# A change to a kernel

A Trainium2 kernel in Tile. Each change is traced through the code before it is run; then its result is given, and at the end why.

## The inputs

From the reference program:

~~~python
D_MODEL = 1024
BATCH = 1
SEQ = 128
DEPTH = 2
DEC_BATCH = 1
DEC_SEQ = 512
PAST_LEN = 128
GRID_W = 64
N_MIXERS = 2
N_A_LAYERS = (DEPTH + 1) // 2
N_B_LAYERS = DEPTH // 2
EXPAND = 2
E_WIDTH = EXPAND * D_MODEL
CHUNK_A = 128
G_A = 8
H_B = 8
D_K = 128
D_V = E_WIDTH // H_B
KW = H_B * D_K
VW = H_B * D_V
CONV_K = 5
CHUNK_B = 64
B_IN_WIDTH = 2 * KW + 2 * VW + 4 * H_B
DEEPNORM_ALPHA = (2.0 * DEPTH) ** 0.25
DEEPNORM_BETA = (8.0 * DEPTH) ** -0.25
LN_EPS = 1e-6
POS_BASE = 10000.0
kernel_name = "hybrid_gmlp_deltanet_diffusion_step"
_first_inputs = setup_inputs
_narrow_inputs = setup_inputs
~~~

The reference program's inputs, by name, type and shape:

~~~text
x_prompt: float32 [1, 128, 1024]
x_sample: float32 [1, 512, 1024]
state_delta: float32 [1, 1, 2, 8, 128, 256]
c: float32 [1, 1024]
c_ctx: float32 [1024]
w_ada: float32 [2, 1024, 3072]
b_ada: float32 [2, 3072]
ln_g: float32 [2, 1024]
ln_b: float32 [2, 1024]
a_w_in: float32 [1, 1024, 6144]
a_ln_g: float32 [1, 2048]
a_ln_b: float32 [1, 2048]
a_w_s: float32 [1, 8, 128, 128]
a_b_s: float32 [1, 8, 128]
a_w_out: float32 [1, 2048, 1024]
b_w_in: float32 [1, 1024, 6176]
b_conv_w: float32 [1, 5, 4096]
b_A_log: float32 [1, 2, 8]
b_dt_bias: float32 [1, 2, 8]
b_norm_g: float32 [1, 256]
b_w_out: float32 [1, 2048, 1024]
~~~

## The kernel

This version passes the check below. Parts that the changes do not touch are left out, as marked.

~~~python
import contextlib
import math
import concourse.bass as bass
import concourse.tile as tile
from concourse import mybir
F32 = mybir.dt.float32
F32R = mybir.dt.float32r
F16 = mybir.dt.float16
AF = mybir.ActivationFunctionType
ALU = mybir.AluOpType
PSUM = bass.MemoryType.PSUM
P = 128
D = 1024
E = 2048
KC = D // P
EC = E // P
NPR = 128
NSA = 512
NT = NPR + NSA
TT = NT // P
HALF = NT // 2
H = 8
DV = 256
CONV = 5
PADN = NT + 2
LN_EPS = 1e-6
ALPHA = (2.0 * 2) ** 0.25
GA = 0.7978845608028654
GB = 0.044715
LV = 7
COUNT = {"pp": 2, "pt": 2, "px": 1, "ps": 3}
WHERE = ("pp", "pp", "pt", "pt", "ps"), ("px", "ps", "ps", "pp", "pp", "pt")
ZLAG = 1
RAWS = 3
HIS = 2
MANUAL = False
NDUM = 1
TUB, U16B, OB, YB, EVLAG = 6, 9, 8, 6, 1
AB = 2
KVB, UQB = 3, 3
SCAN = (0.0, 1.0)
PROMPT = (0, 1)
CONV_AT, CONV_LEN, POST_AT, POST_LEN, NORM_AT, GATE_AT, GATE_STEP = 1.0, 1.0, 2.0, 1.0, 0.0, 2.0, 0.5
ORDER, CAT, CSTEP, CLEN = (0, 1, 2, 3, 4), 0.0, 0.1, 0.6
EXB = 1
TAP0 = 1
EARLY = 2
TAIL, LEFT = 8, 704
TAILA, LOA = 4, (0, 1)
LOB = (1,), (1,)
YLO = (1,)
NFIRST, AHEAD0, XAHEAD, GSQ = 10, 10, 4, 3
GATES = (-1.9, -1.05)
GACT = 0
FILL_LO = (1, 1)
NSPLIT = 4
SPLIT_AT = (1, 1)
def f32(ap):
    return ap.bitcast(F32)
def two(ap):
    return ap.rearrange("p (a b) -> p a b", a=2)
def tok(c):
    s = 0 if c == 0 else 2 + c * P
    return slice(s, s + P)
SLOTS = (("z", -1, 4), ("z", -1, 5), ("head", 2, 0), ("head", 2, 1), ("head", 2, 2), ("head", 2, 3))
PIECES = {"scan": 40, "chunk": 35, "norm_o": 4, "gate_z": 4, "conv": 8, "post_k": 12, "post_q": 6, "post_v": 5, "gates": 32, "residual": 7}
def stages():
    n = len(SLOTS)
    parts = []
    for w in range(-2, H + 1):
        at = lambda d: 0 <= w + d < H
        add = lambda f, arg, t0, t1, k=None: parts.append((f, arg, k or PIECES[f], w + t0, w + t1))
        slots = SLOTS
        if w == H - 2:
            slots = tuple(("z", d, q) for d in (-1, 0, 1) for q in (4, 5))
        elif w > H - 2:
            slots = ()
        for i, (kind, d, q) in enumerate(slots):
            if at(d):
                add("project_" + kind, (w + d, q), i / n, (i + 1) / n, 17)
                if kind == "head":
                    add("conv", (w + d, q), (i + CONV_AT) / n, (i + CONV_AT + CONV_LEN) / n)
                    add(("post_k", "post_q", "post_v", "post_v")[q], (w + d, q), (i + POST_AT) / n,
                        (i + POST_AT + POST_LEN) / n)
        if w == -2:
            add("gates", (), GATES[0] + 2, GATES[1] + 2)
        if w == -1:
            for i in range(TT):
                add("residual", (i,), i / TT, (i + 1) / TT)
        if at(0):
            add("scan", (w,), *SCAN)
        if at(1):
            for i, c in enumerate(ORDER):
                add("chunk", (w + 1, c), CAT + i * CSTEP, CAT + i * CSTEP + CLEN)
        if at(-1):
            add("norm_o", (w - 1,), NORM_AT / n, (NORM_AT + 1) / n)
            for j in range(2):
                add("gate_z", (w - 1, 4 + j), (GATE_AT + GATE_STEP * j) / n, (GATE_AT + 0.5 + GATE_STEP * j) / n)
    return parts
def turns(parts):
    return [i for _, i in sorted((f + (k + 0.5) / n * (t - f), i) for i, (_, _, n, f, t) in enumerate(parts)
                                 for k in range(n))]
class Stream:
    def __init__(self, k, pool, raws, his, lo_engines):
        self.k, self.pool, self.raws, self.his = k, pool, raws, his
        self.lo_engines = lo_engines
        self.items, self.raw, self.parts, self.size, self.at = [], [], [], [], 0
        self.first, self.ahead, self.late = [], raws, {}
        self.split_ahead = his
    def add(self, ap, split=True):
        self.items.append((ap, split))
    def load_to(self, last):
        k, nc = self.k, self.k.nc
        while len(self.raw) < min(last, len(self.items)):
            ap, split = self.items[len(self.raw)]
            size = 1
            for d in ap.shape[1:]:
                size *= d
            if len(self.raw) < len(self.first):
                w = self.first[len(self.raw)]
            else:
                w = k.t(self.pool, [P, D], F32, "wraw", bufs=self.raws)
            dst = w[:, 0:size]
# ... lines 124 to 129 left out
    def split_to(self, last):
        for i in range(max(0, self.at - 1), min(last, len(self.raw))):
            if self.items[i][1] and self.parts[i] is None:
                for _ in self.pieces(i, 1):
                    pass
# ... lines 135 to 142 left out
        self.parts[i] = hl
# ... lines 144 to 149 left out
    def take(self, n=1, lazy=False):
        self.load_to(self.at + self.ahead)
        self.split_to(self.at + (n if lazy else self.split_ahead))
        out = [self.parts[i] or self.raw[i] for i in range(self.at, self.at + n)]
        self.at += n
        return out[0] if n == 1 else out
class Places:
    def __init__(self, **kw):
        self.__dict__.update(kw)
class Trunk:
    def __init__(self, tc, a, o, dbg=None):
        self.tc, self.nc, self.a, self.o = tc, tc.nc, a, o
        self.dbg = dbg
        self.n = 0
    def name(self, s):
        self.n += 1
        return f"{s}_{self.n}"
    def t(self, pool, shape, dt, tag, bufs=None):
        kw = {} if bufs is None else {"bufs": bufs}
        return pool.tile(shape, dt, tag=tag, name=self.name(tag), **kw)
    def pool(self, name, bufs=1, **kw):
        return self.tc.tile_pool(name=name, bufs=bufs, reuse_waits="tile", **kw)
    def dram(self, shape, name):
        return self.tc.dram_tile(shape, F32, name=self.name(name))
    def split(self, hi, lo, src, e_lo=None):
        self.nc.scalar.copy(hi, src)
        (e_lo or self.nc.vector).tensor_tensor(lo, src, f32(hi), op=ALU.subtract)
    def mm3(self, out, l_hi, l_lo, r_hi, r_lo, start, stop):
        mm = self.nc.tensor.matmul
        mm(out, l_hi, r_hi, start=start, stop=False)
        mm(out, l_lo, r_hi, start=False, stop=False)
        mm(out, l_hi, r_lo, start=False, stop=stop)
    def transpose(self, out, src, ident):
        self.nc.tensor.transpose(out, src, ident)
    def rstd(self, sp, var, eps, n=1):
        nc = self.nc
        ve = self.t(sp, [P, n], F32, f"ve{n}")
        nc.vector.tensor_scalar(ve, var, eps, None, op0=ALU.add)
        r = self.t(sp, [P, n], F32, f"rs{n}")
        nc.gpsimd.tensor_tensor(r, ve, self.mhalf[:, 0:n], op=ALU.pow)
        return r
    def gelu2(self, sp, dst, u, n):
        nc = self.nc
        sq = self.t(sp, [P, 512], F32, "gsq", bufs=GSQ)[:, 0:n]
        nc.scalar.activation(sq, u, AF.Square)
        nc.gpsimd.tensor_scalar(sq, sq, GB, 1.0, op0=ALU.mult, op1=ALU.add)
        nc.vector.tensor_tensor(sq, u, sq, op=ALU.mult)
        nc.scalar.activation(sq, sq, AF.Tanh, scale=GA)
        nc.vector.scalar_tensor_tensor(dst, sq, 1.0, u, op0=ALU.add, op1=ALU.mult)
    def constants(self, cp, keep):
        nc, a, t = self.nc, self.a, self.t
        load = nc.sync.dma_start
# ... lines 202 to 224 left out
    def late_constants(self, cp):
        nc, a, t = self.nc, self.a, self.t
        self.ident = t(cp, [P, P], F32, "ident")
        nc.sync.dma_start(self.ident, a["ident"])
        self.gate_d = [self.dram([2, D], "gate") for _ in range(2)]
        self.n1 = [self.dram([P, D], "n1") for _ in range(TT)]
        self.x1 = [self.dram([P, D], "x1") for _ in range(TT)]
    def mod_block(self, sp, pp):
        nc, t = self.nc, self.t
        ps = t(pp, [P, 512], F32, "pmod")
        wa = self.ws.take(2)
        for i in range(2):
            w = wa[i].rearrange("p (k n) -> p k n", k=4)
            for j in range(4):
                nc.tensor.matmul(ps[32 * j : 32 * j + 32, 0:256], self.sil[:, 4 * i + j, :], w[:, j, :],
                                 start=(i == 0), stop=(i == 1), tile_position=(0, 32 * j))
        m = t(sp, [P, 256], F32, "modsb")
        nc.scalar.copy(m, ps[:, 0:256])
        return m
    def mod_shift_scale(self, sp, pp, layer, kc):
        nc = self.nc
        m = self.mod_block(sp, pp)
        pt = self.t(pp, [P, 512], F32, "pmod")
        for s in range(2):
            nc.tensor.matmul(pt[:, 2 * s : 2 * s + 2], m[:, s * P : (s + 1) * P], self.sel2, start=True, stop=True)
        for s in range(2):
            nc.vector.tensor_scalar(self.st[:, layer, kc, s, :], pt[:, 2 * s : 2 * s + 2],
                                    self.b_ada1[:, layer, kc, s : s + 1], None, op0=ALU.add)
    def mod_gate(self, sp, pp, layer, blk):
        nc, t = self.nc, self.t
        m = self.mod_block(sp, pp)
        pg = t(pp, [P, 512], F32, "pmod")
        nc.tensor.matmul(pg[0:2, 0:256], self.sel2, m, start=True, stop=True)
        g = t(sp, [2, 256], F32, "grow")
        cols = slice(blk * 256, (blk + 1) * 256)
        b = t(sp, [2, 256], F32, "gb")
        nc.sync.dma_start(b, self.a["b_adag"][layer : layer + 1, cols].broadcast_to([2, 256]))
        nc.vector.tensor_tensor(g, pg[0:2, 0:256], b, op=ALU.add)
        nc.sync.dma_start(self.gate_d[layer][:, cols], g)
# ... lines 264 to 383 left out
    def out_phase(self, layer, o):
        nc, t = self.nc, self.t
        rt = [t(o.pc, [P, D], F32, f"r{i}") for i in range(TT)]
        gates = [t(o.pc, [P, 2, 512], F32, f"gate{hf}") for hf in range(2)]
# ... lines 388 to 393 left out
        for hf in range(2):
            if layer:
                self.ws.lo_engines = [(nc.gpsimd, nc.vector)[i] for i in LOB[hf]]
            pt = [[(slice(512 // n * j, 512 // n * (j + 1)), o.acc(hf, i + j)) for j in range(n)]
                  for i in range(TT) for n in (1 + hf * (i == TT - 1),)]
            def mms(i, kc, ys, w, part):
                sl = slice(i * P, (i + 1) * P)
                for cols, p in part:
                    self.mm3(p[:, 0 : cols.stop - cols.start], ys[0][:, sl], ys[1][:, sl],
                             w[0][:, kc % 2, cols], w[1][:, kc % 2, cols], kc == 0, kc == EC - 1)
            def done(i, cols, p):
                n = cols.stop - cols.start
                at = hf * 512 + cols.start
                res = rt[i][:, at : at + n]
                tmp = t(o.ps, [P, 512], F32, "otmp", bufs=2)[:, 0:n]
                nc.vector.tensor_tensor(tmp, p[:, 0:n], gates[hf][:, min(i, 1), cols], op=ALU.mult)
                if layer == 0:
                    nc.vector.scalar_tensor_tensor(res, res, ALPHA, tmp, op0=ALU.mult, op1=ALU.add)
                else:
                    (nc.vector if hf else nc.gpsimd).tensor_tensor(res, res, tmp, op=ALU.add)
                if hf:
                    count(i, at, n)
            def count(i, at, n):
                for k in range(at, at + n, 256):
                    nc.vector.bn_stats(stats[:, i, k // 256, :], rt[i][:, k : k + 256])
# ... lines 419 to 448 left out
    def shift(self, sp, mean, r):
        nm = self.t(sp, [P, 1], F32, "onm", bufs=2)
        self.nc.vector.scalar_tensor_tensor(nm, mean, -1.0, r, op0=ALU.mult, op1=ALU.mult)
        return nm
    def load_residual(self, o, layer, i, r):
        nc, a, t = self.nc, self.a, self.t
        if layer == 0:
            nc.sync.dma_start(r, a["x"][i * P : (i + 1) * P, :])
            if i > 0:
                p = t(o.ps, [P, D], F32, "pos", bufs=2)
                nc.sync.dma_start(p, a["pos"][(i - 1) * P : i * P, :])
                nc.gpsimd.tensor_tensor(r, r, p, op=ALU.add)
        else:
            nc.sync.dma_start(r, self.x1[i])
    def ln_rows(self, pool, layer, tag):
        nc, t = self.nc, self.t
        r = t(pool, [P, 2, D], F32, tag)
        nc.sync.dma_start(r, self.a["ln"][layer : layer + 1].broadcast_to([P, 2, D]))
        return r
    def out_a(self, y):
# ... lines 469 to 476 left out
        nc.vector.tensor_tensor(bs, bs, st[:, :, 0, :], op=ALU.add)
        with (self.pool("o_pa", 6, space=PSUM) as ppa, self.pool("o_pt", 2, space=PSUM) as pp,
              self.pool("o_y", 6) as py, self.pool("o_s", 2) as ps, self.pool("o_r", 1) as pc):
            o = Places(pc=pc, ps=ps, tail=TAILA)
            for i in range(1, TAILA // 2 - 1):
                self.ws.late[self.ws.at + EC - i] = lambda: [t(pc, [P, D], F32R, x, bufs=TAILA // 2 - 2)
                                                             for x in ("lhi", "llo")]
            o.acc = lambda hf, i: t(ppa, [P, 512], F32, "pacc")
            def get(hf, kc):
                hi, lo = (t(py, [P, NT], F32R, x) for x in ("yhi", "ylo"))
                self.split(hi, lo, y[:, kc, :])
                return hi, lo
            def finish(i, n, mean, r):
                nm = self.shift(ps, mean, r)
# ... lines 491 to 495 left out
                for q in range(2):
                    pt = t(pp, [P, 4, P], F32, "ptr")
                    ks = slice(4 * q, 4 * q + 4)
                    for j in range(4):
                        kc = 4 * q + j
                        self.transpose(pt[:, j, :], n[:, kc * P : (kc + 1) * P], self.ident)
                    for j in range(4):
                        kc = 4 * q + j
                        scale, bias = gs[:, kc, c : c + 1], bs[:, kc, c : c + 1]
                        if j % 2:
                            nc.vector.tensor_scalar(h[:, kc, :], pt[:, j, :], scale, bias, op0=ALU.mult, op1=ALU.add)
                        else:
                            nc.scalar.activation(h[:, kc, :], pt[:, j, :], AF.Identity, scale=scale, bias=bias)
                    self.split(self.hT_hi[:, ks, sl], self.hT_lo[:, ks, sl], h[:, ks, :], (nc.vector, nc.gpsimd)[LOA[q]])
            o.get, o.finish = get, finish
            self.out_phase(0, o)
    def layer_b(self):
        self.ws.ahead, self.ws.split_ahead = self.ws.raws, self.ws.his
        tc, nc, a, t, pool = self.tc, self.nc, self.a, self.t, self.pool
        self.ws.lo_engines = [nc.gpsimd] * FILL_LO[0] + [nc.vector] * FILL_LO[1]
        self.y_d = [self.dram([P, NT], "yd") for _ in range(EC)]
        self.e_d = self.dram([P, TT, H, P], "ed")
        self.kv_d = [self.dram([P, TT, P + DV], "kvd") for _ in range(H)]
        with contextlib.ExitStack() as banks, pool("b_c") as bc:
            self.banks = {kind: banks.enter_context(pool(f"b_{kind}", n, space=PSUM)) for kind, n in COUNT.items()}
            self.masks = t(bc, [P, 4, P], F32, "masks")
            nc.sync.dma_start(self.masks, a["masks"])
            self.wm = t(bc, [P, LV + 1, 2, P], F16, "wm")
            nc.sync.dma_start(self.wm, a["wm"])
            self.ones = t(bc, [P, 1], F32, "ones")
            nc.vector.memset(self.ones, 1.0)
            self.id16 = t(bc, [P, P], F16, "id16")
            nc.scalar.copy(self.id16, self.ident)
            self.convw = t(bc, [P, H, 4, CONV], F32, "convw")
            nc.sync.dma_start(self.convw, a["convw"])
            self.ngT = t(bc, [P, 2], F32, "ngT")
            nc.sync.dma_start(self.ngT, a["ngT"])
            nc.vector.tensor_scalar(self.ngT, self.ngT, 0.5, None, op0=ALU.mult)
            self.scal = t(bc, [P, 6, TT, H], F32, "scal")
            self.neg = t(bc, [P, 2, TT, H], F32, "neg")
            self.beta = t(bc, [P, TT, 2, H], F32, "beta")
            with pool("b_1", 1) as self.b1, pool("b_2", 2) as self.b2, contextlib.ExitStack() as self.last:
                self.bg = self.last.enter_context(pool("b_g", 1))
                self.lnb = self.ln_rows(self.bg, 0, "lnb0")
                nc.scalar.mul(self.lnb, self.lnb, ALPHA)
                self.xp = [t(self.b1, [P, NT + 6], F32, f"xp{i}") for i in range(2)]
                for x in self.xp:
                    nc.gpsimd.memset(x, 0.0)
                self.nxp = 0
                self.kq, self.ch, self.oo, self.ssq, self.acc, self.zz, self.f = {}, {}, {}, {}, {}, {}, {}
                with (tc.manual_schedule() if MANUAL else contextlib.nullcontext()):
                    parts = stages()
                    gens = [getattr(self, f)(*arg) for f, arg, *_ in parts]
                    count = [0] * len(gens)
                    for i in turns(parts):
                        count[i] += self.step(gens[i], parts[i]) is None
                    for i, g in enumerate(gens):
                        count[i] += sum(1 for _ in g)
                        want = count[i] + 1
                        if parts[i][2] != want:
                            print("PIECES", parts[i], want)
                self.last.close()
                self.out_b()
    def bank(self, kind, shape):
        return self.t(self.banks[kind], shape, F32, kind)
    def step(self, gen, part):
        return next(gen, 1)
    def residual(self, i):
        nc, t = self.nc, self.t
        for k in range(2):
            n = t(self.bg, [P, D // 2], F32, "rn", bufs=3)
            cols = slice(k * D // 2, (k + 1) * D // 2)
            nc.sync.dma_start(n, self.n1[i][:, cols])
            yield
            nc.vector.tensor_tensor(n, n, self.lnb[:, 0, cols], op=ALU.mult)
            yield
            nc.vector.tensor_tensor(n, n, self.lnb[:, 1, cols], op=ALU.add)
            nc.sync.dma_start(self.x1[i][:, cols], n)
            yield
    def gates(self):
        nc, a, t = self.nc, self.a, self.t
        sp = self.bg
# ... lines 578 to 580 left out
        for n in range(2):
            ps = self.bank("pp", [P, 512])
            for kc in range(KC):
                sl = slice(n * HALF, (n + 1) * HALF)
                self.mm3(ps[0:32, 0:HALF], w_hi[:, kc, :], w_lo[:, kc, :], self.hT_hi[:, kc, sl],
                         self.hT_lo[:, kc, sl], kc == 0, kc == KC - 1)
            nc.scalar.copy(abT[:, n * HALF : (n + 1) * HALF], ps[0:32, 0:HALF])
            yield
        pa = self.bank("pt", [P, TT, 2, 2 * H])
        for c in range(TT):
            self.transpose(pa[:, c], abT[:, c * P : (c + 1) * P], self.ident[0:32, 0:32])
        yield
        rows = t(sp, [P, 2, 2 * H], F32, "abrow")
        nc.sync.dma_start(rows, a["arow"].broadcast_to([P, 2, 2 * H]))
        bcast = lambda r: r[:, None, :].broadcast_to([P, TT, 2 * H])
        shape = [P, TT, 2 * H]
        x = t(sp, shape, F32, "gx")
        nc.vector.tensor_tensor(x, pa[:, :, 0, :], bcast(rows[:, 1]), op=ALU.add)
        bt = self.beta.rearrange("p c d h -> p c (d h)")
        nc.scalar.activation(bt, pa[:, :, 1, :], AF.Tanh, scale=0.5)
        nc.vector.tensor_scalar(bt, bt, 0.5, 0.5, op0=ALU.mult, op1=ALU.add)
# ... lines 602 to 608 left out
        nc.vector.tensor_tensor(e, e, d, op=ALU.mult)
        s2 = t(sp, shape, F32, "gs2")
        nc.vector.tensor_tensor(s2, e, e, op=ALU.mult)
        acc = t(sp, shape, F32, "gacc")
        nc.vector.tensor_scalar(acc, s2, 2.0 / 15.0, 2.0 / 13.0, op0=ALU.mult, op1=ALU.add)
        for k in (11, 9, 7, 5, 3, 1):
            nc.vector.tensor_tensor(acc, acc, s2, op=ALU.mult)
            nc.vector.tensor_scalar(acc, acc, 2.0 / k, None, op0=ALU.add)
        nc.vector.tensor_tensor(acc, acc, e, op=ALU.mult)
# ... lines 618 to 629 left out
        for q, (lhs, dr) in enumerate(((m[:, 2], 0), (m[:, 3], 1), (m[:, 0], 0), (m[:, 1], 1), (ones, 0), (ones, 1))):
# ... lines 631 to 677 left out
    def project_head(self, h, q):
        nc = self.nc
        xp = self.xp[self.nxp % 2]
        self.nxp += 1
        self.acc[h, q] = xp
        def evac(n, ps):
            if n == 0:
                nc.scalar.copy(xp[:, 2 : 2 + NPR], ps[:, 0:NPR])
                nc.scalar.copy(xp[:, 4 + NPR : 4 + HALF], ps[:, NPR:HALF])
            else:
                nc.scalar.copy(xp[:, 4 + HALF : 4 + NT], ps[:, 0:HALF])
        yield from self.project(evac)
    def conv(self, h, q):
        nc, t = self.nc, self.t
        xp = self.acc[h, q]
# ... lines 693 to 710 left out
    def gap(self, xp):
        self.nc.gpsimd.memset(xp[:, 2 + NPR : 4 + NPR], 0.0)
    def squares(self, s, xp, dst):
        nc = self.nc
        sq = xp[:, 2 : 2 + PADN]
        nc.scalar.activation(sq, s, AF.Square)
        yield
        for c in range(TT):
            nc.tensor.matmul(dst[:, c : c + 1], sq[:, tok(c)], self.ones, start=True, stop=True)
        self.gap(xp)
        yield
    def sumsq(self, src, dst):
        junk = self.t(self.b1, [P, 256], mybir.dt.bfloat16, "junk")
        n = src.shape[-1]
        self.nc.scalar.activation(junk[:, 0:n], src, AF.Square, accum_out=dst)
    def flip(self, src, c0):
        p = self.bank("px", [P, 4, P])
        n = TT - 1 if c0 else 1
        for c in range(n):
            self.transpose(p[:, c, :], src(c0 + c), self.ident)
        return p[:, 0:n, :]
    def post_k(self, h, q):
        nc, t = self.nc, self.t
        b1, b2 = self.b1, self.b2
        s, xp = self.acc[h, q]
        hi, lo = self.kq[h] = [t(b1, [P, TT, 2, P], F32R, x, bufs=3) for x in ("kqh", "kql")]
        kn = t(b1, [P, TT, P], F32, "nat")
        px = self.bank("px", [P, 4, P])
        yield from self.squares(s, xp, px[:, 1, 0:TT])
        self.transpose(px[:, 0, :], s[:, tok(0)], self.ident)
# ... lines 741 to 743 left out
        yield
        p = self.flip(lambda c: s[:, tok(c)], 1)
        yield
        nc.vector.tensor_tensor(kn[:, 1:TT, :], p, rk[:, 1:TT, None].broadcast_to([P, TT - 1, P]), op=ALU.mult)
        yield
        nc.sync.dma_start(self.kv_d[h][:, :, 0:P], kn)
        for c0 in (1, 0):
            p = self.flip(lambda c: kn[:, c, :], c0)
            yield
            sl = slice(c0, c0 + p.shape[1])
            nc.scalar.copy(hi[:, sl, 0, :], p)
            yield
            nc.vector.tensor_tensor(lo[:, sl, 0, :], p, f32(hi)[:, sl, 0, :], op=ALU.subtract)
            if c0:
                yield
    def post_q(self, h, q):
        nc, t = self.nc, self.t
        s, xp = self.acc[h, q]
        hi, lo = self.kq[h]
        ssq = self.ssq[h] = t(self.b1, [P, TT], F32, "ssq", bufs=5)
        px = self.bank("px", [P, 4, P])
        yield from self.squares(s, xp, px[:, 0, 0:TT])
        nc.vector.tensor_copy(ssq, px[:, 0, 0:TT])
        yield
        s4 = s[:, tok(1).start : tok(4).stop].rearrange("p (c n) -> p c n", c=4)
        self.split(hi[:, 1:TT, 1, :], lo[:, 1:TT, 1, :], s4, nc.gpsimd)
        yield
        self.split(hi[:, 0, 1, :], lo[:, 0, 1, :], s[:, tok(0)], nc.gpsimd)
        yield
    def post_v(self, h, q):
        nc, t = self.nc, self.t
        s, _ = self.acc[h, q]
        v = t(self.b1, [P, TT, P], F32, "nat")
        for c0 in (1, 0):
            p = self.flip(lambda c: s[:, tok(c)], c0)
            yield
            nc.scalar.mul(v[:, c0 : c0 + p.shape[1], :], p, 0.5)
            if c0:
                yield
        nc.sync.dma_start(self.kv_d[h][:, :, P * (q - 1) : P * q], v)
        yield
    def chunk(self, h, c):
        nc, a, t = self.nc, self.a, self.t
        b1, b2 = self.b1, self.b2
        m = self.masks
        hi, lo = self.kq[h]
        half = lambda: self.bank("pt", [P, 2, P])
        tu = lambda: t(b1, [P, 2, 2, P], F16, "TU", bufs=TUB)
        if c == ORDER[0]:
            self.ex = t(b1, [P, TT, P], F32, "ex", bufs=EXB)
            nc.sync.dma_start(self.ex, self.e_d[:, :, h, :])
            self.ch[h] = {}
        ex = self.ex[:, c, :]
        if True:
            pg = half()
            self.mm3(pg, hi[:, c, 0, :], lo[:, c, 0, :], hi[:, c], lo[:, c], True, True)
            yield
            g = t(b1, [P, P], F32, "ge", bufs=AB)
            nc.vector.tensor_tensor(g, pg[:, 0], ex, op=ALU.mult)
            pe = t(b1, [P, P], F32, "pe", bufs=U16B)
            nc.vector.tensor_tensor(pe, pg[:, 1], ex, op=ALU.mult)
            A = t(b1, [P, 2, P], F32, "A", bufs=AB)
            for d in range(2):
                nc.vector.scalar_tensor_tensor(A[:, d], g, self.beta[:, c, d, h : h + 1], m[:, 1 - d],
                                               op0=ALU.mult, op1=ALU.mult)
            A16 = t(b1, [P, 2, P], F16, "A16", bufs=5)
            nc.gpsimd.tensor_tensor(A16, A, self.ident[:, None, :].broadcast_to([P, 2, P]), op=ALU.add)
            L16 = t(b1, [P, 2, P], F16, "L16", bufs=5)
            nc.gpsimd.tensor_tensor(L16, A, A16, op=ALU.subtract)
            yield
            p = half()
            for d in range(2):
                nc.tensor.matmul(p[:, d], A16[:, d], self.id16, start=True, stop=True)
            yield
            x = tu()
            nc.vector.tensor_tensor(x[:, 0], p, self.wm[:, 0], op=ALU.mult)
            nc.gpsimd.tensor_tensor(x[:, 1], A16, self.wm[:, LV], op=ALU.mult)
            T, U = x[:, 0], x[:, 1]
            yield
            for l in range(1, LV):
                last = l == LV - 1
                p = half()
                for d in range(2):
                    nc.tensor.matmul(p[:, d], A16[:, d], T[:, d], start=True, stop=True)
                yield
                y = t(b1, [P, 2, P], F16, "Y", bufs=YB)
                nc.vector.tensor_tensor(y, p, self.wm[:, l], op=ALU.mult)
                yield
                p = self.bank("pt", [P, 2, 2, P])
                for d in range(2):
                    if not last:
                        nc.tensor.matmul(p[:, 0, d], U[:, d], y[:, d], start=True, stop=True)
                    nc.tensor.matmul(p[:, 1, d], y[:, d], U[:, d], start=True, stop=True)
                yield
                if last:
                    U = t(b1, [P, 2, P], F16, "U16", bufs=U16B)
                    nc.scalar.copy(U, p[:, 1])
                else:
                    x = tu()
                    nc.scalar.copy(x, p)
                    T, U = x[:, 0], x[:, 1]
                yield
            p = half()
            for d in range(2):
                nc.tensor.matmul(p[:, d], U[:, d], self.id16, start=True, stop=True)
            yield
            T = t(b1, [P, 2, P], F16, "Y", bufs=YB)
            nc.scalar.copy(T, p)
            yield
            p = half()
            for d in range(2):
                nc.tensor.matmul(p[:, d], A16[:, d], T[:, d], start=True, stop=False)
                nc.tensor.matmul(p[:, d], L16[:, d], T[:, d], start=False, stop=False)
                nc.tensor.matmul(p[:, d], self.id16, T[:, d], start=False, stop=True)
            yield
            r = t(b1, [P, 2, P], F16, "TU", bufs=TUB)
            nc.vector.tensor_tensor(r, self.ident[:, None, :].broadcast_to([P, 2, P]), p, op=ALU.subtract)
            yield
            p = half()
            for d in range(2):
                nc.tensor.matmul(p[:, d], r[:, d], U[:, d], start=True, stop=True)
            yield
            dl = t(b1, [P, 2, P], F16, "D16", bufs=U16B)
            nc.scalar.copy(dl, p)
            self.ch[h][c] = U, dl, pe
            yield
    def scan(self, h):
        nc, a, t = self.nc, self.a, self.t
        if h == 0:
            self.ws.lo_engines = [nc.gpsimd]
            self.last.close()
            self.b0 = self.last.enter_context(self.pool("b_0", 1))
        b1 = self.b0
        (khi, klo), ch = self.kq[h], self.ch[h]
        o = self.oo[h] = [None] * TT
        def own(tag, bufs, n=DV):
            return [t(b1, [P, n], F32R, tag + x, bufs=bufs) for x in ("h", "l")]
        def state(d):
            s = t(b1, [P, DV], F32, "S", bufs=4)
            nc.sync.dma_start(s, a["state"][d, h])
            hl = own("S", 3)
            self.split(*hl, s)
            return s, hl
        def load(c):
            kv = t(b1, [P, P + DV], F32, "kv", bufs=KVB)
            nc.sync.dma_start(kv, self.kv_d[h][:, c, :])
            return kv
        seen = [0] * TT
        def unit(c, d, kv):
            S = nxt[d] if c else None
            parts = own
            U, dl, pe = ch[c]
            more = c == 0 or c != (4 if d == 0 else 1)
            lo_sub = lambda dst, src, hi: nc.vector.tensor_tensor(dst, src, f32(hi), op=ALU.subtract)
            if o[c] is None:
                o[c] = t(b1, [P, DV], F32, "o", bufs=OB)
            ur, dr = parts("u", UQB, P)
            nc.gpsimd.tensor_scalar(ur, U[:, d], 1.0, 0.0, op0=ALU.mult, op1=ALU.add)
            nc.gpsimd.tensor_scalar(dr, dl[:, d], 1.0, 0.0, op0=ALU.mult, op1=ALU.add)
            v = kv[:, P : P + DV]
            rh, rl = parts("r", 3)
            if S is None:
                self.split(rh, rl, v)
            if S is not None:
                s, (sh, sl) = S
                p = self.bank("ps", [P, 2, DV])
                for q in range(2):
                    self.mm3(p[:, q], khi[:, c, q, :], klo[:, c, q, :], sh, sl, True, True)
                yield
                rf = t(b1, [P, DV], F32, "rf", bufs=2)
                nc.vector.scalar_tensor_tensor(rf, p[:, 0], self.neg[:, d, c, h : h + 1], v, op0=ALU.mult, op1=ALU.add)
                yield
                nc.scalar.copy(rh, rf)
                yield
                lo_sub(rl, rf, rh)
                eg = self.scal[:, d, c, h : h + 1]
                if not seen[c]:
                    nc.scalar.activation(o[c], p[:, 1], AF.Copy, scale=eg)
                else:
                    nc.vector.scalar_tensor_tensor(o[c], p[:, 1], eg, o[c], op0=ALU.mult, op1=ALU.add)
            qf = t(b1, [P, P], F32, "qf")
            nc.gpsimd.tensor_tensor(qf, pe, self.masks[:, 2 + d], op=ALU.mult)
            qhi, qlo = parts("q", UQB, P)
            nc.gpsimd.tensor_scalar(qhi, qf, 1.0, 0.0, op0=ALU.mult, op1=ALU.add)
            nc.gpsimd.tensor_tensor(qlo, qf, f32(qhi), op=ALU.subtract)
            yield
            p = self.bank("ps", [P, 2, DV])
            self.mm3(p[:, 0], ur, dr, rh, rl, True, True)
            if more:
                kh, kl = parts("kd", UQB, P)
                sc = self.scal[:, 2 + d, c, h : h + 1]
                nc.scalar.activation(kh, kv[:, 0:P], AF.Copy, scale=sc)
                nc.vector.scalar_tensor_tensor(kl, kv[:, 0:P], sc, f32(kh), op0=ALU.mult, op1=ALU.subtract)
            yield
            vh, vl = parts("vn", 3)
            beta = self.beta[:, c, d, h : h + 1]
            nc.scalar.activation(vh, p[:, 0], AF.Copy, scale=beta)
            yield
            nc.vector.scalar_tensor_tensor(vl, p[:, 0], beta, f32(vh), op0=ALU.mult, op1=ALU.subtract)
            yield
            p2 = None
            if more:
                p2 = p[:, 0]
                self.mm3(p2, kh, kl, vh, vl, True, True)
            self.mm3(p[:, 1], qhi, qlo, vh, vl, True, True)
            yield
            if p2 is not None:
                s2 = t(b1, [P, DV], F32, "S", bufs=4)
                if S is None:
                    nc.scalar.copy(s2, p2)
                    nc.sync.dma_start(self.o["new_state"][d, h], s2)
                else:
                    nc.vector.scalar_tensor_tensor(s2, S[0], self.scal[:, 4 + d, c, h : h + 1], p2,
                                                   op0=ALU.mult, op1=ALU.add)
            if c == 0 and d == 0:
                nc.scalar.copy(o[c], p[:, 1])
            else:
                nc.vector.tensor_tensor(o[c], o[c], p[:, 1], op=ALU.add)
            seen[c] += 1
            yield
            if more and S is not None:
                hl = parts("S", 3)
                nc.scalar.copy(hl[0], s2)
                yield
                lo_sub(hl[1], s2, hl[0])
                nxt[d] = (s2, hl)
        def together(*live):
            live = list(live)
            while live:
                for g in list(live):
                    if next(g, 0) == 0:
                        live.remove(g)
                if live:
                    yield
        nxt = [state(0), state(1)]
        prompt = load(0)
        for s in range(4):
            units = [unit(1 + s, 0, load(1 + s)), unit(4 - s, 1, load(4 - s))]
            if s in PROMPT:
                units.append(unit(0, PROMPT.index(s), prompt))
            yield from together(*units)
    def norm_o(self, h):
        nc, t = self.nc, self.t
        b2 = self.b2
        o, ssq = self.oo[h], self.ssq[h]
        sso = t(b2, [P, TT], F32, "sso")
        for c in range(TT):
            self.sumsq(o[c], sso[:, c : c + 1])
        yield
        qe = t(b2, [P, TT], F32, "qe")
        e = float(P) * LN_EPS
        nc.vector.tensor_scalar(qe, ssq, e, e * 4.0 * LN_EPS, op0=ALU.mult, op1=ALU.add)
        nc.vector.scalar_tensor_tensor(qe, sso, 1.0 / DV, qe, op0=ALU.mult, op1=ALU.add)
        f = self.rstd(b2, qe, 0.0, TT)
        yield
        for c in range(TT):
            nc.gpsimd.tensor_scalar(o[c], o[c], f[:, c : c + 1], 0.0, op0=ALU.mult, op1=ALU.add)
        yield
    def project_z(self, h, q):
        nc = self.nc
        if h == H - 2:
            z2 = self.t(self.b1, [P, NT + 6], F32, f"xp{q - 4}")[:, 0:NT]
        else:
            z2 = self.t(self.b1, [P, NT], F32, "z2", bufs=2)
        self.zz[h, q] = z2
        def evac(n, ps):
            dst = z2[:, n * HALF : (n + 1) * HALF]
            nc.scalar.activation(dst, ps[:, 0:HALF], AF.Tanh, scale=0.5)
            nc.vector.scalar_tensor_tensor(dst, dst, 1.0, ps[:, 0:HALF], op0=ALU.add, op1=ALU.mult)
        yield from self.project(evac)
    def gate_z(self, h, q):
        nc, t = self.nc, self.t
        z2, o = self.zz[h, q], self.oo[h]
        j = q - 4
        for c0 in (1, 0):
            p = self.flip(lambda c: o[c][:, j * P : (j + 1) * P], c0)
            yield
            sl = slice(c0 * P, (c0 + p.shape[1]) * P)
            nc.vector.scalar_tensor_tensor(z2[:, sl], p.rearrange("p c n -> p (c n)"), self.ngT[:, j : j + 1],
                                           z2[:, sl], op0=ALU.mult, op1=ALU.mult)
        nc.sync.dma_start(self.y_d[2 * h + j], z2)
        yield
    def out_b(self):
        nc, a, t = self.nc, self.a, self.t
        with self.pool("ob_c") as pc:
            o = Places(pc=pc, ps=pc, tail=TAIL)
            place = lambda: [t(self.b1, [P, TT, 2, P], F32R, x, bufs=3).rearrange("p c k n -> p (c k n)")
                             for x in ("kqh", "kql")]
            for i in range(1, TAIL // 2 - 1):
                self.ws.late[len(self.ws.items) - i] = place
            ln1 = self.ln_rows(pc, 1, "ln1")
            pair, resident = [None], []
            def acc(hf, i):
                return self.bank(WHERE[hf][i], [P, 512])
            def get(hf, kc):
                if kc >= KC and hf == 1:
                    return [x[:, kc - KC, :] for x in resident]
                if kc == KC:
                    resident[:] = [t(self.ph, [P, KC, NT], F32R, x) for x in ("hThi", "hTlo")]
                if kc < KC and kc % 2 == 0:
                    pair[:] = [t(self.b1, [P, TT, 2, P], F32R, x, bufs=3).rearrange("p c k n -> p (c k n)")
                               for x in ("kqh", "kql")]
                if kc < KC:
                    hi, lo = (x[:, kc % 2 * NT : (kc % 2 + 1) * NT] for x in pair)
                else:
                    hi, lo = (x[:, kc - KC, :] for x in resident)
                y = t(self.b2, [P, PADN], F32, "cacc")[:, 0:NT]
                nc.sync.dma_start(y, self.y_d[kc])
                self.split(hi, lo, y, (nc.gpsimd, nc.vector)[YLO[kc % len(YLO)]])
                return hi, lo
# ... lines 1054 to 1070 left out
        def ada(layer, blk):
            for i in range(2):
                s.add(a["w_ada"][layer, blk, i], split=False)
# ... lines 1074 to 1111 left out
def trunk(tc, a, o, dbg=None):
    Trunk(tc, a, o, dbg).run()
def sincos(pos, dim):
    import numpy as np
    n = np.float32
    omega = n(1.0) / (n(10000.0) ** (np.arange(dim // 2, dtype=n) / n(dim // 2)))
    ang = pos.astype(n)[:, None] * omega.astype(n)[None, :]
    return np.concatenate([np.sin(ang), np.cos(ang)], axis=-1).astype(n)
def layout(i):
    import numpy as np
    c_ = np.ascontiguousarray
    a = {}
    x = np.concatenate([i["x_prompt"][0], i["x_sample"][0]], axis=0)
    a["x"] = c_(x)
    a["xT"] = c_(x.T.reshape(KC, P, NT))
    er, ec = sincos(np.arange(8), 512), sincos(np.arange(64), 512)
    a["posr"] = c_(er.T.reshape(4, P, 8).transpose(1, 0, 2))
    a["posc"] = c_(ec.T.reshape(4, P, 64).transpose(1, 0, 2))
    a["pos"] = c_(np.concatenate([np.repeat(er, 64, axis=0), np.tile(ec, (8, 1))], axis=1))
    cc = np.stack([i["c_ctx"], i["c"][0]], axis=0)
    a["cT"] = c_(cc.T.reshape(KC, P, 2).transpose(1, 0, 2))
    r = np.arange(P)
    a["sel2"] = c_((r[:, None] % 32 == np.arange(2)[None, :]).astype(np.float32))
    w = i["w_ada"].reshape(2, KC, P, 3 * D)
    ss = w[..., : 2 * D].reshape(2, KC, P, 2, KC, P).transpose(0, 4, 2, 1, 3, 5).reshape(2, KC, P, KC, 256)
    gt = w[..., 2 * D :].reshape(2, KC, P, 4, 256).transpose(0, 3, 2, 1, 4)
    w = np.concatenate([ss, gt], axis=1)
    a["w_ada"] = c_(w.reshape(2, KC + 4, P, 2, 4, 256).transpose(0, 1, 3, 2, 4, 5))
    a["b_adaT"] = c_(i["b_ada"][:, : 2 * D].reshape(2, 2, KC, P).transpose(3, 0, 2, 1))
    a["b_adag"] = c_(i["b_ada"][:, 2 * D :])
    w = i["a_w_in"][0].reshape(KC, P, 3, E)
    a["w_v"] = c_(w[:, :, 1, :].reshape(KC, P, 4, 512).transpose(2, 1, 0, 3))
    a["w_uz"] = c_(w[:, :, 0::2, :].reshape(KC, P, 2, EC, P).transpose(3, 2, 1, 0, 4))
    a["wsT"] = c_(i["a_w_s"][0].transpose(2, 0, 1))
    a["a_gT"] = c_(i["a_ln_g"][0].reshape(EC, P).T)
    a["a_b"] = c_(i["a_ln_b"])
    a["a_bs"] = c_(i["a_b_s"][0].reshape(1, 8 * P))
    for n, s in (("a_wo", "a_w_out"), ("b_wo", "b_w_out")):
        a[n] = c_(i[s][0].reshape(EC, P, 2, 512).transpose(2, 1, 0, 3))
    ln = np.stack([i["ln_g"], i["ln_b"]], axis=1)
    a["ln"] = c_(ln)
    a["lnT"] = c_(ln[0].reshape(2, KC, P).transpose(2, 0, 1))
    w = i["b_w_in"][0].reshape(KC, P, 6176)
    q, k = (w[:, :, s : s + D].reshape(KC, P, H, 1, P) for s in (0, D))
    v, z = (w[:, :, s : s + E].reshape(KC, P, H, 2, P) for s in (2 * D, 2 * D + E))
    a["w_b"] = c_(np.concatenate([k, q, v, z], axis=3).transpose(2, 3, 1, 0, 4))
    a["w_ab"] = c_(w[:, :, 6144:].transpose(1, 0, 2))
    w = i["b_conv_w"][0]
    q, k = (w[:, s : s + D].reshape(CONV, H, 1, P) for s in (0, D))
    v = w[:, 2 * D :].reshape(CONV, H, 2, P)
    a["convw"] = c_(np.concatenate([k, q, v], axis=2).transpose(3, 1, 2, 0))
    a["arow"] = c_(np.stack([i["b_A_log"][0].reshape(16), i["b_dt_bias"][0].reshape(16)])[None])
    a["ngT"] = c_(i["b_norm_g"][0].reshape(2, P).T)
    a["state"] = c_(i["state_delta"][0, 0])
    p, f = r[:, None], r[None, :]
    a["ident"] = c_((p == f).astype(np.float32))
    a["masks"] = c_(np.stack([p > f, p < f, p <= f, p >= f], axis=1).astype(np.float32))
    wm = []
    for l in range(LV):
        b = 1 << l
        low = (p // (2 * b) == f // (2 * b)) & (p // b % 2 == 1) & (f // b % 2 == 0)
        m = (p == f).astype(np.float16) - low.astype(np.float16)
        wm.append(np.stack([m, m.T], axis=1))
    wm.append(wm[0][:, ::-1])
    a["wm"] = c_(np.stack(wm, axis=1))
    return a
_OUTS = [("y_prompt", (NPR, D)), ("y_sample", (NSA, D)), ("new_state", (2, H, P, DV))]
def kernel(**inputs):
    import numpy as np
    import concourse.bacc as bacc
    from concourse.bass_utils import run_bass_kernel_spmd
    nc = bacc.Bacc("TRN2", target_bir_lowering=False, num_devices=1)
    arrays, a, o = {}, {}, {}
    for name, v in layout({k: np.asarray(v) for k, v in inputs.items()}).items():
        arrays[f"in_{name}"] = v
        a[name] = nc.dram_tensor(f"in_{name}", v.shape, mybir.dt.from_np(v.dtype), kind="ExternalInput").ap()
    for name, shape in _OUTS:
        o[name] = nc.dram_tensor(f"out_{name}", shape, F32, kind="ExternalOutput").ap()
    with tile.TileContext(nc) as tc:
        trunk(tc, a, o)
    r = run_bass_kernel_spmd(nc, [arrays], core_ids=[0]).results[0]
    return (r["out_y_prompt"].reshape(1, NPR, D), r["out_y_sample"].reshape(1, NSA, D),
            r["out_new_state"].reshape(1, 1, 2, H, P, DV))
~~~

## The check

Each version is built for the chip and then run in the instruction-level simulator with its race detector on. The run must end, and the outputs must be finite and agree with the reference within bounds. A version can fail by a data race, a semaphore race, a deadlock, NaN or inf, wrong values, a read of memory that it has not written, or a refusal by the build. The simulator fills memory that was never written with NaN and refuses most reads of bytes that still belong to an earlier tile. Tile gives a tile its slot at its first write; tiles of one tag take their slots in the order in which the code first writes them, while other ready work may be reordered; a deadlock over slots is found when the kernel is built.

## Change 1, to the kernel above

~~~diff
--- before.py
+++ after.py
@@ -34,12 +34,14 @@
 RAWS = 3
 HIS = 2
 MANUAL = False
+PRIO = {}
 NDUM = 1
 TUB, U16B, OB, YB, EVLAG = 6, 9, 8, 6, 1
 AB = 2
 KVB, UQB = 3, 3
 SCAN = (0.0, 1.0)
-PROMPT = (0, 1)
+STEPS = ((0, 0), (0, 1)), ((1, 0), (4, 1)), ((2, 0), (3, 1)), ((3, 0), (2, 1)), ((4, 0), (1, 1))
+RB, SB = 2, 3
 CONV_AT, CONV_LEN, POST_AT, POST_LEN, NORM_AT, GATE_AT, GATE_STEP = 1.0, 1.0, 2.0, 1.0, 0.0, 2.0, 0.5
 ORDER, CAT, CSTEP, CLEN = (0, 1, 2, 3, 4), 0.0, 0.1, 0.6
 EXB = 1
@@ -520,7 +522,7 @@
             self.banks = {kind: banks.enter_context(pool(f"b_{kind}", n, space=PSUM)) for kind, n in COUNT.items()}
             self.masks = t(bc, [P, 4, P], F32, "masks")
             nc.sync.dma_start(self.masks, a["masks"])
-            self.wm = t(bc, [P, LV + 1, 2, P], F16, "wm")
+            self.wm = t(bc, [P, LV + 1, P], F16, "wm")
             nc.sync.dma_start(self.wm, a["wm"])
             self.ones = t(bc, [P, 1], F32, "ones")
             nc.vector.memset(self.ones, 1.0)
@@ -559,7 +561,9 @@
     def bank(self, kind, shape):
         return self.t(self.banks[kind], shape, F32, kind)
     def step(self, gen, part):
-        return next(gen, 1)
+        off = PRIO.get(part[0], 0)
+        with (self.tc.high_priority(off) if off else contextlib.nullcontext()):
+            return next(gen, 1)
     def residual(self, i):
         nc, t = self.nc, self.t
         for k in range(2):
@@ -788,7 +792,6 @@
         m = self.masks
         hi, lo = self.kq[h]
         half = lambda: self.bank("pt", [P, 2, P])
-        tu = lambda: t(b1, [P, 2, 2, P], F16, "TU", bufs=TUB)
         if c == ORDER[0]:
             self.ex = t(b1, [P, TT, P], F32, "ex", bufs=EXB)
             nc.sync.dma_start(self.ex, self.e_d[:, :, h, :])
@@ -804,50 +807,59 @@
             nc.vector.tensor_tensor(pe, pg[:, 1], ex, op=ALU.mult)
             A = t(b1, [P, 2, P], F32, "A", bufs=AB)
             for d in range(2):
-                nc.vector.scalar_tensor_tensor(A[:, d], g, self.beta[:, c, d, h : h + 1], m[:, 1 - d],
+                nc.vector.scalar_tensor_tensor(A[:, 1 - d], g, self.beta[:, c, d, h : h + 1], m[:, 1 - d],
                                                op0=ALU.mult, op1=ALU.mult)
             A16 = t(b1, [P, 2, P], F16, "A16", bufs=5)
             nc.gpsimd.tensor_tensor(A16, A, self.ident[:, None, :].broadcast_to([P, 2, P]), op=ALU.add)
             L16 = t(b1, [P, 2, P], F16, "L16", bufs=5)
             nc.gpsimd.tensor_tensor(L16, A, A16, op=ALU.subtract)
             yield
+            x = t(b1, [P, 640], F16, "TU", bufs=TUB)
+            full = x[:, 0 : 4 * P].rearrange("p (s k n) -> p s k n", s=2, k=2)
             p = half()
             for d in range(2):
-                nc.tensor.matmul(p[:, d], A16[:, d], self.id16, start=True, stop=True)
-            yield
-            x = tu()
-            nc.vector.tensor_tensor(x[:, 0], p, self.wm[:, 0], op=ALU.mult)
-            nc.gpsimd.tensor_tensor(x[:, 1], A16, self.wm[:, LV], op=ALU.mult)
-            T, U = x[:, 0], x[:, 1]
+                nc.tensor.matmul(p[:, d], A16[:, 1 - d], self.id16, start=True, stop=True)
+            yield
+            nc.vector.tensor_tensor(full[:, :, 0], p, self.wm[:, 0:2], op=ALU.mult)
+            nc.gpsimd.tensor_tensor(full[:, :, 1], A16, self.wm[:, 0:2], op=ALU.mult)
+            U = full[:, :, 1]
             yield
             for l in range(1, LV):
+                b = 1 << l
+                n = P // (2 * b)
                 last = l == LV - 1
+                cols = lambda d: full[:, d, 0].rearrange("p (j k b) -> p j k b", k=2, b=b)[:, :, d]
                 p = half()
                 for d in range(2):
-                    nc.tensor.matmul(p[:, d], A16[:, d], T[:, d], start=True, stop=True)
+                    nc.tensor.matmul(p[:, 0, d * 64 : d * 64 + 64], A16[:, 1 - d], cols(d), start=True, stop=True)
                 yield
-                y = t(b1, [P, 2, P], F16, "Y", bufs=YB)
-                nc.vector.tensor_tensor(y, p, self.wm[:, l], op=ALU.mult)
+                y = t(b1, [P, P], F16, "Y", bufs=YB)
+                yc = y.rearrange("p (j k b) -> p k j b", k=2, b=b)
+                pair = lambda ap: ap.rearrange("p (k j b) -> p k j b", k=2, b=b)
+                nc.vector.tensor_tensor(yc, pair(p[:, 0]), pair(self.wm[:, l + 1]), op=ALU.mult)
                 yield
-                p = self.bank("pt", [P, 2, 2, P])
+                part = x[:, 0 : 4 * P + 2 * b].rearrange("p (s n) -> p s n", s=2)[:, :, 0 : 2 * P]
+                part = part.rearrange("p s (j k b) -> p s j k b", k=2, b=b)[:, :, :, 0]
+                p = half()
                 for d in range(2):
                     if not last:
-                        nc.tensor.matmul(p[:, 0, d], U[:, d], y[:, d], start=True, stop=True)
-                    nc.tensor.matmul(p[:, 1, d], y[:, d], U[:, d], start=True, stop=True)
+                        nc.tensor.matmul(p[:, d, 0:64], full[:, 1 - d, 1], yc[:, d], start=True, stop=True)
+                    nc.tensor.matmul(p[:, d, 64:P], y, part[:, d, n:], start=True, stop=True)
                 yield
                 if last:
                     U = t(b1, [P, 2, P], F16, "U16", bufs=U16B)
-                    nc.scalar.copy(U, p[:, 1])
+                    for d in range(2):
+                        nc.scalar.copy(U[:, d, d * 64 : d * 64 + 64], p[:, d, 64:P])
+                        nc.gpsimd.tensor_scalar(U[:, d, 64 - d * 64 : P - d * 64], full[:, d, 1, 64 - d * 64 : P - d * 64],
+                                                1.0, 0.0, op0=ALU.mult, op1=ALU.add)
                 else:
-                    x = tu()
-                    nc.scalar.copy(x, p)
-                    T, U = x[:, 0], x[:, 1]
+                    nc.scalar.copy(part, p.rearrange("p s (j b) -> p s j b", b=b))
                 yield
             p = half()
             for d in range(2):
                 nc.tensor.matmul(p[:, d], U[:, d], self.id16, start=True, stop=True)
             yield
-            T = t(b1, [P, 2, P], F16, "Y", bufs=YB)
+            T = t(b1, [P, 2, P], F16, "T16", bufs=YB)
             nc.scalar.copy(T, p)
             yield
             p = half()
@@ -856,7 +868,7 @@
                 nc.tensor.matmul(p[:, d], L16[:, d], T[:, d], start=False, stop=False)
                 nc.tensor.matmul(p[:, d], self.id16, T[:, d], start=False, stop=True)
             yield
-            r = t(b1, [P, 2, P], F16, "TU", bufs=TUB)
+            r = t(b1, [P, 2, P], F16, "R16", bufs=YB)
             nc.vector.tensor_tensor(r, self.ident[:, None, :].broadcast_to([P, 2, P]), p, op=ALU.subtract)
             yield
             p = half()
@@ -879,7 +891,7 @@
         def own(tag, bufs, n=DV):
             return [t(b1, [P, n], F32R, tag + x, bufs=bufs) for x in ("h", "l")]
         def state(d):
-            s = t(b1, [P, DV], F32, "S", bufs=4)
+            s = t(b1, [P, DV], F32, "S", bufs=SB)
             nc.sync.dma_start(s, a["state"][d, h])
             hl = own("S", 3)
             self.split(*hl, s)
@@ -898,10 +910,10 @@
             if o[c] is None:
                 o[c] = t(b1, [P, DV], F32, "o", bufs=OB)
             ur, dr = parts("u", UQB, P)
-            nc.gpsimd.tensor_scalar(ur, U[:, d], 1.0, 0.0, op0=ALU.mult, op1=ALU.add)
-            nc.gpsimd.tensor_scalar(dr, dl[:, d], 1.0, 0.0, op0=ALU.mult, op1=ALU.add)
+            nc.gpsimd.tensor_scalar(ur, U[:, 1 - d], 1.0, 0.0, op0=ALU.mult, op1=ALU.add)
+            nc.gpsimd.tensor_scalar(dr, dl[:, 1 - d], 1.0, 0.0, op0=ALU.mult, op1=ALU.add)
             v = kv[:, P : P + DV]
-            rh, rl = parts("r", 3)
+            rh, rl = parts("r", RB)
             if S is None:
                 self.split(rh, rl, v)
             if S is not None:
@@ -935,7 +947,7 @@
                 nc.scalar.activation(kh, kv[:, 0:P], AF.Copy, scale=sc)
                 nc.vector.scalar_tensor_tensor(kl, kv[:, 0:P], sc, f32(kh), op0=ALU.mult, op1=ALU.subtract)
             yield
-            vh, vl = parts("vn", 3)
+            vh, vl = parts("vn", RB)
             beta = self.beta[:, c, d, h : h + 1]
             nc.scalar.activation(vh, p[:, 0], AF.Copy, scale=beta)
             yield
@@ -948,7 +960,7 @@
             self.mm3(p[:, 1], qhi, qlo, vh, vl, True, True)
             yield
             if p2 is not None:
-                s2 = t(b1, [P, DV], F32, "S", bufs=4)
+                s2 = t(b1, [P, DV], F32, "S", bufs=SB)
                 if S is None:
                     nc.scalar.copy(s2, p2)
                     nc.sync.dma_start(self.o["new_state"][d, h], s2)
@@ -976,11 +988,14 @@
                 if live:
                     yield
         nxt = [state(0), state(1)]
-        prompt = load(0)
-        for s in range(4):
-            units = [unit(1 + s, 0, load(1 + s)), unit(4 - s, 1, load(4 - s))]
-            if s in PROMPT:
-                units.append(unit(0, PROMPT.index(s), prompt))
+        prompt = None
+        for step in STEPS:
+            units = []
+            for c, d in step:
+                kv = load(c) if c else prompt or load(c)
+                if c == 0:
+                    prompt = kv
+                units.append(unit(c, d, kv))
             yield from together(*units)
     def norm_o(self, h):
         nc, t = self.nc, self.t
@@ -1166,14 +1181,15 @@
     p, f = r[:, None], r[None, :]
     a["ident"] = c_((p == f).astype(np.float32))
     a["masks"] = c_(np.stack([p > f, p < f, p <= f, p >= f], axis=1).astype(np.float32))
-    wm = []
-    for l in range(LV):
+    odd = lambda x, b: x // b % 2
+    join = lambda b, m, n: ((m == n) * 1 - ((m // (2 * b) == n // (2 * b)) & (odd(m, b) != odd(n, b)))).astype(np.float16)
+    m = join(1, p, f)
+    wm = [np.where(p >= f, m, 0), np.where(p <= f, m, 0)]
+    for l in range(1, LV):
         b = 1 << l
-        low = (p // (2 * b) == f // (2 * b)) & (p // b % 2 == 1) & (f // b % 2 == 0)
-        m = (p == f).astype(np.float16) - low.astype(np.float16)
-        wm.append(np.stack([m, m.T], axis=1))
-    wm.append(wm[0][:, ::-1])
-    a["wm"] = c_(np.stack(wm, axis=1))
+        cols = np.argsort(odd(r, b), kind="stable")
+        wm.append(join(b, p, f)[:, cols])
+    a["wm"] = c_(np.stack(wm, axis=1).astype(np.float16))
     return a
 _OUTS = [("y_prompt", (NPR, D)), ("y_sample", (NSA, D)), ("new_state", (2, H, P, DV))]
 def kernel(**inputs):
~~~

### Trace

1. The hunks, in order.
- Constants: `PRIO = {}` is new; `PROMPT` gives way to `STEPS` (five steps of two units); `RB, SB = 2, 3`. The hunk ends above `SLOTS`, and no hunk reaches `PIECES`.
- layer_b: tile `wm` becomes [P, 8, P] F16.
- step: `high_priority` around `next` when PRIO holds an offset.
- chunk: `A[:, 1 - d]`; one [P, 640] tile of tag TU per chunk; half-width level matmuls in "pt" banks; Y becomes [P, P]; new tags T16 and R16.
- scan: S slots go 4 to 3, r and vn go 3 to 2; U and dl are read at `1 - d`; the prompt becomes a step of its own.
- layout: `wm` is rebuilt as 2 + 6 planes.

2. step. `PRIO.get(part[0], 0)` is 0 for every part, so `nullcontext` is taken and `next(gen, 1)` is unchanged.

3. Do A, A16 and the masks agree? Mask 0 is p > f and mask 1 is p < f. For d=0 the upper matrix lands in A slot 1; for d=1 the lower one lands in slot 0. `p[:, d]` transposes `A16[:, 1 - d]`, so p slot 0 is lower (direction 0) and slot 1 upper (direction 1). wm plane 0 keeps p >= f, plane 1 p <= f. So `full[:, s, 0]` is T of direction s, and `full[:, s, 1]` is U of direction 1-s. Both halves of x[:, 0:512] are written here before any level reads them.

4. Do the level loops address the right columns?
- l=1: b=2, n=32. `cols(0)` takes the blocks with k=0 of T0 and `cols(1)` those with k=1 of T1, 64 columns each, into `p[:, 0, 0:64]` and `[64:128]`. Host plane l+1=2 is sorted even blocks first, which matches `pair`. y goes back to natural column order through `yc`.
- `part`: the stride of s is 256+b. Slot 0 starts at 0 and takes blocks k=0; slot 1 starts at 256+b and so takes blocks k=1. The first n blocks are T, the next n are U.
- l=3: b=8, n=8; the slot stride is 264, and slot 1's last block ends at 512.
- l=6: b=64, n=1; the slice is 512+128 = 640, exactly the tile. Planes 2 to 7 exist.

For U in slot 0 (direction 1, columns k=0), the old columns have nonzeros only in their own block. In y, columns k=0 hold the identity there, and columns k=1 hold minus the upper part of direction 1. So `y` transposed times that half keeps rows k=0 and adds the right rows k=1. Slot 1 mirrors this. The algebra holds.

5. The last level. ScalarE copies columns d*64.. of each slot from PSUM and GpSimd the other 64 from SBUF; together they fill U. GpSimd has no PSUM operand here. The later matmuls pair A16, L16 and U slot by slot, all direction 1-slot, and scan reads `1 - d`. Closed by `U[:, 1 - d]` and `dl[:, 1 - d]`.

6. Space. b_c loses 2048 bytes. b_1 gains 1536 (TU), loses 1536 (Y) and gains 3072 twice (T16, R16). b_0 loses 1024 + 2048 + 2048. During scan the sum is -1024 bytes. The total of the out_b phase cannot be formed, since parts of out_phase are left out.

7. Do S slots suffice within one head? state(0) and state(1) take two; the prompt's s2 for d=0 takes the third and is released after its DMA to new_state, so the d=1 one follows. In step ((1,0),(4,1)), the first s2 is the last reader of direction 0's old S, which frees a slot for the second. With a free pool, as slots are handed out, this moves on.

8. How many pieces does scan now make? Yields of a unit with S and `more`: after p, rf, rh, the q split, kd, vh, vl, the output mm3, seen, hl[0]: 10. Without `more`: 9. `together` yields only while something stays live, so a step yields as often as its longest unit. Old scan: 10+10+10+9 = 39, plus the finishing call makes 40, which is `PIECES["scan"]: 40`. The prompt units ran beside longer ones and cost nothing.

New scan: the step ((0,0),(0,1)) has S None, so it yields after the q split, the first mm3, vh, vl, the output mm3 and seen: 6. Then 10+10+10+9. The sum is 45, plus the finish makes 46. `PIECES` still says 40. For chunk the count stays 4+24+6 = 34, plus 1 = 35.

9. What do the missing 6 calls do? `turns(parts)` gives scan exactly 40 calls. The remainder runs in `for i, g in enumerate(gens): count[i] += sum(1 for _ in g)`, after the turns of all heads; the mismatch only prints "PIECES". After 40 calls of head 0, the four earlier steps used 36 yields, and the last step, (4,0) and (1,1), has made 4: p, rf, rh, and then rl, qhi and qlo. Not yet traced: `self.mm3(p[:, 0], ur, dr, rh, rl, True, True)` and everything after it, the final `o[c]` add included.

10. Does that only give late values, or block? In head 0's last step both units have written rh and rl. RB is 2, so both slots of "rh" and both of "rl" stay taken until that mm3 runs. Head 1's scan begins with unit(0,0), whose `self.split(rh, rl, v)` needs an "rh" slot. It can be had only after head 0's deferred mm3.

Could the scheduler pull that mm3 forward, since its inputs are ready? Its output is a fresh `self.bank("ps", ...)`, and tiles of one tag are first written in code order. In that order it follows every "ps" tile of heads 1 to 7. The first "ps" tile of head 1 is written by mm3 from head 1's rh, which waits for the slot. So head 1's rh waits for head 0's tail, the tail waits for head 1's "ps" tile, and that waits for head 1's rh. The cycle closes.

11. Does the old count of 3 for r matter? It would have left one slot, but `RB` is 2, so nothing is left. kd and vn are not yet written at the cut and play no part.

12. Values, if the build got through: `norm_o` of head 0 runs in the next window and reads o[4] and o[1] before their final add is traced, so dependency tracking would order the read first. The result would be finite and wrong. This comes behind the slot cycle, since it needs a built kernel.

13. Weighing. The rebuilt inverse in chunk holds by steps 3 to 5. The scan's 46 pieces against 40 turns is certain, because the counts depend on nothing at run time. It strands two r tiles per tag with two slots, and the order of "ps" first writes keeps the stranded mm3 from moving up. The forecast is a slot deadlock found at the build, with wrong values as the fault behind it.

Verdict before the run: it deadlocks (chance of passing: 4 in 100).

### Result

The version deadlocked.

~~~text
DeadlockException: Deadlock detected!
Tile ul_1466_7833 (needed by I-7835, InstTensorScalarPtr from kernel.py::914) is waiting for a slot of tag 'ul' of pool 'b_0' (bufs=3); all of that tag's slots are held by ul_1420_7683, ul_1425_7696, ul_1459_7819.
Tile uh_1465_7832 (needed by I-7834, InstTensorScalarPtr from kernel.py::913) is waiting for a slot of tag 'uh' of pool 'b_0' (bufs=3); all of that tag's slots are held by uh_1419_7682, uh_1424_7695, uh_1458_7818.
Tile qf_1552_8154 (needed by I-8155, InstTensorTensor from kernel.py::937) is waiting for a slot of tag 'qf' of pool 'b_0' (bufs=1); all of that tag's slots are held by qf_1469_7840.
Tile qh_1470_7842 (needed by I-7844, InstTensorScalarPtr from kernel.py::939) is waiting for a slot of tag 'qh' of pool 'b_0' (bufs=3); all of that tag's slots are held by qh_1439_7776, qh_1442_7784, qh_1463_7828.
Tile kv_1617_8421 (needed by I-8422, InstDMACopy from kernel.py::901) is waiting for a slot of tag 'kv' of pool 'b_0' (bufs=3); all of that tag's slots are held by kv_1456_7815, kv_1518_8043, kv_1519_8045.
Tile rh_1460_7822 (needed by I-7824, InstTensorCopy from kernel.py::177) is waiting for a slot of tag 'rh' of pool 'b_0' (bufs=2); all of that tag's slots are held by rh_1421_7686, rh_1426_7699.
Tile kdh_1570_8212 (needed by I-8214, InstActivation from kernel.py::947) is waiting for a slot of tag 'kdh' of pool 'b_0' (bufs=3); all of that tag's slots are held by kdh_1486_7888, kdh_1489_7896, kdh_1567_8204.
Tile ex_2243_10861 (needed by I-10862, InstDMACopy from kernel.py::797) is waiting for a slot of tag 'ex' of pool 'b_1' (bufs=1); all of that tag's slots are held by ex_1845_9328.
Tile U16_1807_9168 (needed by I-9170, InstTensorScalarPtr from kernel.py::853) is waiting for a slot of tag 'U16' of pool 'b_1' (bufs=9); all of that tag's slots are held by U16_1258_7018, U16_1301_7178, U16_1342_7350, U16_1386_7523, U16_1409_7635, U16_1656_8551, U16_1699_8711, U16_1740_8883, U16_1784_9056.
[cut]
~~~

## Trying a fix

Steps 8 to 10 found it: 46 pieces against `"scan": 40`. The stranded tail of head 0's last step holds rh_1421 and rh_1426, both slots at bufs=2, so rh_1460 of head 1 waits; uh_1419 and uh_1424 show the same cut.

~~~diff
--- before.py
+++ after.py
@@ -66,5 +66,5 @@
     return slice(s, s + P)
 SLOTS = (("z", -1, 4), ("z", -1, 5), ("head", 2, 0), ("head", 2, 1), ("head", 2, 2), ("head", 2, 3))
-PIECES = {"scan": 40, "chunk": 35, "norm_o": 4, "gate_z": 4, "conv": 8, "post_k": 12, "post_q": 6, "post_v": 5, "gates": 32, "residual": 7}
+PIECES = {"scan": 46, "chunk": 35, "norm_o": 4, "gate_z": 4, "conv": 8, "post_k": 12, "post_q": 6, "post_v": 5, "gates": 32, "residual": 7}
 def stages():
     n = len(SLOTS)
~~~

With 46 turns each scan ends inside its window, before the next head's split and `norm_o`; the five steps fit two r and vn slots and three S slots. Eight o slots still wait only on `gate_z`, as before. Remaining risks are values in the rebuilt inverse and space: outside the scan phase b_c and b_1 together grow by 4096 bytes per partition, likely absorbed. Both look small beside the certain count. Chance of passing: 86 in 100.

The patched version passed the check.

The run confirms that 46 turns remove the deadlock and that the rebuilt inverse and the space pass as well; it was not made on a chip. The patch cures the fault for the check, adds no extra order and gives up nothing of the change. The closing loop in `layer_b` still only prints a mismatch, so raising an error there would catch the next one.

## Why change 1 failed

Two rules decide the case. `turns(parts)` grants a generator exactly the calls that its part lists, for `scan` those in `PIECES`, and the code traces whatever is left after the turns of all heads. Tiles of one tag are first written in code order, a settled rule of the builder, so a product stranded that way cannot take its "ps" tile ahead of those traced in the turns.

Before the change, 39 yields plus the finish matched 40, because the prompt units ran beside longer ones.

On a chip. The build stops while the instructions are being ordered, so no program exists and nothing reaches a chip.

The trace in hindsight. Steps 8 to 10 decided it, and the passing run bears out the count.

Step 10 is false in "it follows every "ps" tile of heads 1 to 7": those heads are cut short too, and their tails are traced after head 0's, so it follows only their tiles traced during the turns. The cycle needs only head 1's first tile.

Step 12's second fault, `norm_o` reading before the final add, is absent from the patched version, since its scan finishes in its turns. That fault was not run. The "ps" link rests on the first-write rule, as the printed part of the message shows no "ps" tile.

To carry over. When a change alters the steps of a generator that is driven by a fixed table of turn counts, recount its yields against the table. If some are left over, list which tiles the cut leaves unread and compare them with that tag's slots. Look too for code traced in the turns that reads a tile before a left-over step writes it.
